# A change to a kernel

A Trainium2 kernel in raw Bass. Each change is traced through the code before it is run; then its result is given, and at the end why.

## The inputs

From the reference program:

~~~python
D_MODEL = 2048
BATCH = 1
SEQ = 256
DEPTH = 1
DEC_BATCH = 8
DEC_SEQ = 8
PAST_LEN = 2048
PAGE_SIZE = 128
HG_HEADS = 8
HG_DK = 128
HG_DV = 128
HG_WIDTH = HG_HEADS * HG_DV
HG_CHUNK = 64
DA_HEADS = 8
DA_DH = 64
DA_DV = 2 * DA_DH
DA_WIDTH = DA_HEADS * DA_DV
N_BUCKETS = 32
REL_MAX_DISTANCE = 128
Q_BLOCK = 128
D_FF = ((8 * D_MODEL // 3 + 255) // 256) * 256
RMS_EPS = 1e-6
NEG_INF = -1e30
_IN_SIZES = (HG_HEADS * HG_DK, HG_HEADS * HG_DK, HG_WIDTH, HG_WIDTH,
             2 * DA_HEADS * DA_DH, 2 * DA_HEADS * DA_DH, DA_WIDTH, D_MODEL, D_MODEL)
IN_SPLIT_POINTS = tuple(int(s) for s in np.cumsum(_IN_SIZES)[:-1])
N_IN = int(sum(_IN_SIZES))
kernel_name = 'hgrn2_diffattn_gated_hybrid_step'
_drawn_inputs = setup_inputs
def setup_inputs(seed: int = 0) -> dict:
    key = jax.random.key(seed)
    ks = jax.random.split(key, 26)
    n_pages = PAST_LEN // PAGE_SIZE
    n_used = DEC_BATCH * n_pages
    n_pool = n_used + max(1, n_used // 4)
    f32 = jnp.float32
    def nrm(k, shape, scale):
        return jax.random.normal(k, shape, f32) * scale
    def gain(k, shape):
        return 1.0 + 0.02 * jax.random.normal(k, shape, f32)
    page_table = jax.random.permutation(ks[5], n_pool)[:n_used].reshape(DEC_BATCH, n_pages).astype(jnp.int32)
    return {
        'x_prompt': nrm(ks[0], (BATCH, SEQ, D_MODEL), 1.0),
        'x_sample': nrm(ks[1], (DEC_BATCH, DEC_SEQ, D_MODEL), 1.0),
        'cache_k': nrm(ks[2], (DEPTH, n_pool, PAGE_SIZE, 2 * DA_HEADS, DA_DH), 1.0),
        'cache_v': nrm(ks[3], (DEPTH, n_pool, PAGE_SIZE, DA_HEADS, DA_DV), 1.0),
        'state_hgrn': nrm(ks[4], (DEPTH, DEC_BATCH, HG_HEADS, HG_DK, HG_DV), 0.5),
        'page_table': page_table,
        'norm_mix_pre': gain(ks[6], (DEPTH, D_MODEL)),
        'norm_mix_post': gain(ks[7], (DEPTH, D_MODEL)),
        'norm_ffn_pre': gain(ks[8], (DEPTH, D_MODEL)),
        'norm_ffn_post': gain(ks[9], (DEPTH, D_MODEL)),
        'w_in': nrm(ks[10], (DEPTH, D_MODEL, N_IN), D_MODEL ** -0.5),
        'hg_lb_logits': nrm(ks[11], (DEPTH + 1, HG_HEADS * HG_DK), 0.1),
        'hg_norm_w': gain(ks[12], (DEPTH, HG_DV)),
        'da_lambda_q1': nrm(ks[13], (DEPTH, DA_DH), 0.1),
        'da_lambda_k1': nrm(ks[14], (DEPTH, DA_DH), 0.1),
        'da_lambda_q2': nrm(ks[15], (DEPTH, DA_DH), 0.1),
        'da_lambda_k2': nrm(ks[16], (DEPTH, DA_DH), 0.1),
        'da_subln_w': gain(ks[17], (DEPTH, DA_DV)),
        'rel_bias_table': nrm(ks[18], (N_BUCKETS, 2 * DA_HEADS), 0.5),
        'w_branch_hg': nrm(ks[19], (DEPTH, HG_WIDTH, D_MODEL), HG_WIDTH ** -0.5),
        'w_branch_da': nrm(ks[20], (DEPTH, DA_WIDTH, D_MODEL), DA_WIDTH ** -0.5),
        'w_out': nrm(ks[21], (DEPTH, D_MODEL, D_MODEL), D_MODEL ** -0.5),
        'w_ffn_up': nrm(ks[22], (DEPTH, D_MODEL, 2 * D_FF), D_MODEL ** -0.5),
        'w_ffn_down': nrm(ks[23], (DEPTH, D_FF, D_MODEL), D_FF ** -0.5),
    }
def setup_inputs(seed=0):
    import zlib
    import numpy as np
    out = dict(_drawn_inputs(seed))
    spreads = {}
    factors = {'norm_mix_post': 3.429,
     'norm_ffn_pre': 3.44,
     'norm_ffn_post': 4.814,
     'hg_norm_w': 6.201,
     'da_subln_w': 4.38}
    for name, (base, spread) in spreads.items():
        noise = np.random.default_rng([zlib.crc32(name.encode()), seed]).standard_normal(out[name].shape)
        drawn = base * np.exp(spread * noise) if base else spread * noise
        out[name] = jnp.asarray(drawn.astype(out[name].dtype))
    for name, factor in factors.items():
        out[name] = (out[name] * factor).astype(out[name].dtype)
    return out
~~~

## The kernel

This version passes the check below. Parts that the changes do not touch are left out, as marked.

~~~python
from contextlib import ExitStack
import concourse.bass as bass
from concourse import mybir
ALU = mybir.AluOpType
ACT = mybir.ActivationFunctionType
AX_X = mybir.AxisListType.X
F32 = mybir.dt.float32
F32R = mybir.dt.float32r
I32 = mybir.dt.int32
P = 128
D_MODEL, D_FF = 2048, 5632
SEQ, NB, NQ = 256, 8, 8
T = SEQ + NB * NQ
HEADS, MAPS, DH, DV = 8, 16, 64, 128
PAGE, PAGES, POOL = 128, 16, 160
PAST = PAGE * PAGES
CHUNK, CHUNKS = 64, T // 64
# ... lines 18 to 20 left out
LAM_INIT = 0.2
SCALE = DH ** -0.5
KT = D_MODEL // P
FT_N = D_FF // P
RAW, HALVES = 8, 4
# ... lines 26 to 38 left out
        self.slot = slots
        self.use, self.ahead = {}, {}
        seen, held = [0] * RING, dict(ahead)
        for item, slot in slots.items():
# ... lines 43 to 67 left out
class Steps:
# ... lines 69 to 74 left out
    def done(self, ins, name):
        assert self.names[self.next] == name, (self.names[self.next], name)
        self.next += 1
        ins.then_inc(self.sem, 1)
    def last(self, rnd):
        return self.at(rnd, self.names[-1])
def build(nc, xT, ck, cv, st, pt, w_in, w_hg, w_da, w_out, w_up, w_dn, nrm, hgw, lbl, lamv,
          table, c_ident, c_scan, c_causal, c_own, c_pick, c_hot, c_coef,
          y_T, k_T, v_T, h_p, h_s):
    with ExitStack() as ctx:
        def sb(name, shape, dt=F32, where=None):
# ... lines 86 to 96 left out
        nrm_w = sb("nrm_w", [P, 4, KT])
# ... lines 98 to 105 left out
        o_all = sb("o_all", [P, KT, T])
        o_hg, o_da = o_all[:, 0:HEADS, :], o_all[:, HEADS:, :]
        stage = [sb(f"stage{j}", [P, 4, T]) for j in range(2)]
        ps = ctx.enter_context(nc.psum_tensor("ps", [P, 8, 512], F32))
# ... lines 110 to 113 left out
        x_hi = sb("x_hi", [P, KT, T], F32R, at_in)
        x_lo = sb("x_lo", [P, KT, T], F32R, at_in)
# ... lines 116 to 125 left out
        x_raw = sb("x_raw", [P, KT, T], F32, at_x)
# ... lines 127 to 195 left out
        m_hi = sb("m_hi", [P, KT, T], F32R, at_branch)
        m_lo = sb("m_lo", [P, KT, T], F32R, at_branch)
        br_hi = [x_hi[:, 0:HEADS, :], sb("br_hi1", [P, HEADS, T], F32R, at_branch)]
        br_lo = [x_hi[:, HEADS:, :], sb("br_lo1", [P, HEADS, T], F32R, at_branch)]
        G4 = [gates[:, 0], gates[:, 1], stage[0][:, :, :], stage[1][:, :, :]]
# ... lines 201 to 206 left out
        h2_hi = sb("h2_hi", [P, KT, T], F32R)
        h2_lo = sb("h2_lo", [P, KT, T], F32R)
# ... lines 209 to 212 left out
        hidden = sb("hidden", [P, FT_N, T])
        hid_hi = [sb(f"hid_hi{j}", [P, T], F32R) for j in range(HALVES)]
        hid_lo = [sb(f"hid_lo{j}", [P, T], F32R) for j in range(HALVES)]
# ... lines 216 to 228 left out
        u_act = Steps(sem("u_act"), "h0 s0 h1 s1 h2 s2 h3 s3 h4 s4 h5 s5 h6 s6 lb_e lam_e h7 s7 root")
# ... lines 230 to 237 left out
        h_pe = Steps(sem("h_pe"), "scores vk i_t kd_t a ds o_s0 pd_t pv o ds_s", 1)
# ... lines 239 to 254 left out
        d_act = Steps(sem("d_act"), "h6 hh sq rt dh0 dh1")
        d_vec = Steps(sem("d_vec"), "l6 hl r n dl0 dl1")
        b_act = Steps(sem("b_act"), "e0 e1 e2 e3 hi0 hi1")
        b_vec = Steps(sem("b_vec"), "yh0 yh1 yd0 sum0 lo0 yd1 sum1 lo1")
# ... lines 259 to 261 left out
        m_vec = Steps(sem("m_vec"), "part sum", 1)
# ... lines 263 to 265 left out
        e_act = Steps(sem("e_act"), "rt ha rs h0 h1 sq0 h2 h3 sq1 h4 h5 sq2 h6 h7 sq3 rt2")
# ... lines 267 to 274 left out
        t_act = Steps(sem("t_act"), "q0 w0 q1 w1 q2 w2 q3 w3 q4 w4 q5 w5 q6 w6 q7 w7")
# ... lines 276 to 282 left out
        def w_granule(w, q, n):
            return w.rearrange("s q p n -> q s p n")[q][bass.ds(n, 1)].rearrange("a p n -> (a p) n")
        def load(sp, r, slot, src, first=False):
            if not first:
                sp.wait_ge(lo_ready, r - RAW + 1)
            sp.dma_start(raw[slot][:, :], src).then_inc(raw_landed[slot], 16)
        def split_hi(act, r, slot, use, first=False):
            act.wait_ge(raw_landed[slot], 16 * (use + MORE[slot]))
            if not first:
                act.wait_ge(granule_used, r - HALVES + 1)
            act.activation(w_hi[slot % HALVES][:, :], raw[slot][:, :], ACT.Copy).then_inc(hi_ready, 1)
        def split_lo(dve, r, slot, q=None):
            half = (slot if q is None else q) % HALVES
            dve.wait_ge(hi_ready, r + 1)
            dve.tensor_tensor(w_lo[half][:, :], raw[slot][:, :],
                              w_hi[half][:, :].bitcast(F32), ALU.subtract).then_inc(lo_ready, 1)
        def first_hi(act, r, slot, use):
            act.wait_ge(raw_landed[slot], 16 * use)
            if not isinstance(r, int) or r >= HALVES:
                act.wait_ge(granule_used, r - HALVES + 1)
            act.activation(w_hi[slot % HALVES][:, :], raw[slot][:, :], ACT.Copy).then_inc(hi_ready, 1)
# ... lines 304 to 309 left out
        def round_hi(act, r, kind, q):
            d = 8 * FIRST + 16 * r + (8 if kind == "D" else 0) + q
            act.wait_ge(*landed(r, (kind, q)))
            act.wait_ge(granule_used, d - HALVES + 1)
            act.activation(w_hi[q % HALVES][:, :], raw[ring_of(r).slot[kind, q]][:, :], ACT.Copy).then_inc(hi_ready, 1)
# ... lines 315 to 320 stand in the diff
            wl = w_lo[slot % HALVES][:, :].rearrange("p (c m k) -> p c m k", c=2, m=4)
            for m in range(4):
                if q == 0:
                    free(m)
# ... lines 325 to 341 stand in the diff
        def entry_products(pe, q):
            def xh(c):
                return x_hi[:, 2 * q + c, :]
            pe.wait_ge(u_act.sem, u_act.at(0, f"h{q}"))
            pe.wait_ge(hi_ready, q + 1)
            half_products(pe, w_hi[q % HALVES][:, :], xh, 0, q == 0, False)
            pe.wait_ge(u_vec.sem, u_vec.at(0, f"l{q}"))
            half_products(pe, w_hi[q % HALVES][:, :], lambda c: x_lo[:, 2 * q + c, :], 0, False, False)
            pe.wait_ge(lo_ready, q + 1)
            half_products(pe, w_lo[q % HALVES][:, :], xh, 0, False, q == 7).then_inc(granule_used, 1)
        def in_products(pe, r, q, free, bank=0):
            products(pe, r, q, lambda c: x_hi[:, 2 * q + c, :], lambda c: x_lo[:, 2 * q + c, :], bank, q, 8, free)
# ... lines 354 to 365 left out
        def last_sums(pe, src, last, bank, at):
            for c in range(2):
                token_sums(pe, c, last, bank, at, start=False, stop=True)
            token_sums(pe, 2, src, bank, at, start=True, stop=False)
            return token_sums(pe, 2, last, bank, at, start=False, stop=True)
        def token_roots(act, bank, at):
            act.activation(root[:, 0:2], ps[:, bank:bank + 2, at], ACT.Sqrt, scale=1.0 / D_MODEL, bias=eps_c[:, 0:1])
# ... lines 373 to 388 left out
        def head_loads(pool, h):
            pool.wait_ge(h_pe.sem, h_pe.at(h - 1, "vk"))
            pool.wait_ge(h_vec.sem, h_vec.at(h - 1, "nmax"))
            for dst, tile in ((mq, DQT), (mk, DKT), (mv, DVT)):
                pool.dma_start(dst[:, :], uT[bass.ds(tile + h, 1)].rearrange("a p t -> (a p) t")).then_inc(head_landed, 16)
# ... lines 394 to 397 left out
        def state_load(pool, h):
            pool.wait_ge(h_vec.sem, h_vec.at(h, "nmax"))
            pool.dma_start(s0[:, :, :], st.rearrange("b h p v -> h p b v")[
                bass.ds(h, 1)].rearrange("a p b v -> (a p) b v")).then_inc(s0_landed, 16)
        def read_set(dve, s, to, stored, bank=0):
            dve.wait_ge(stage_free, stored)
            for m in range(4):
                bank_ready(dve, s, m, 8 * s + 8)
                dve.tensor_tensor(stage[to][:, m, :], ps[:, bank + m, 0:T], rs_all[:, :], ALU.mult).then_inc(set_out, 1)
# ... lines 407 to 410 left out
        def act_head(act, q, h):
            x = stage[0]
            if q == 1:
                h_act.begin()
                act.wait_ge(set_out, 4 * hg_set(h) + 2)
                act.wait_ge(h_pool.sem, h_pool.last(h - 1))
# ... lines 417 to 455 left out
        def vec_head(dve, q, h):
# ... lines 457 to 504 left out
            def new_state(b, bank):
                for k in range(4 * b, 4 * b + 4):
                    last = SEQ + NQ * k + NQ - 1
# ... lines 508 to 519 left out
            if q == 6:
                dve.wait_ge(h_pe.sem, h_pe.at(h, "o_s0"))
                chain(dve.tensor_copy(state[:, 0, :], ps[:, 4, 0:DV]), "st1")
                for c in range(1, 4):
                    last = CHUNK * c + CHUNK - 1
# ... lines 525 to 536 left out
        def pe_head(pe, q, h):
# ... lines 538 to 545 left out
            if q == 0:
                h_pe.begin()
                pe.wait_ge(head_landed, HEAD_LOADS * (h + 1))
                pe.wait_ge(v_vec.sem, v_vec.last(h - 1))
# ... lines 550 to 607 left out
        def store_set(pool, s, at, tile):
            pool.wait_ge(set_out, 4 * s + 4)
            pool.dma_start(uT[bass.ds(tile, 4)].rearrange("c p t -> p c t"), stage[at][:, :, :]).then_inc(u_stored, 16)
# ... lines 611 to 770 left out
        def turn(pe, r):
            pe.wait_ge(k_act.sem, k_act.at(r, "p"))
            pe.wait_ge(h_vec.sem, h_vec.last(r))
# ... lines 774 to 810 left out
        def act_gates(act, r):
            act_pages(act, r, "q")
            for q in range(1, 8):
# ... lines 814 to 816 left out
                    act_pages(act, r, "silu")
                if q in (3, 5, 7):
# ... lines 819 to 825 stand in the diff
                round_hi(act, r, "D", q)
                if q == 2:
# ... lines 828 to 840 left out
        def act_last(act):
# ... lines 842 to 847 left out
            round_hi(act, r, "D", 2)
            act_pages(act, r, "pn")
# ... lines 850 to 856 stand in the diff
            act_pages(act, r, "ot")
        def vec_gates(dve, r):
# ... lines 859 to 889 left out
            read_set(dve, hg_set(r + 1), 0, SETS_U + 1)
            vec_pages(dve, r, "o")
# ... lines 892 to 899 stand in the diff
            low(0, 6, "l6")
            round_lo(dve, r, "D", 0)
# ... lines 902 to 912 left out
            dve.wait_ge(d_act.sem, d_act.at(0, "hh"))
# ... lines 914 to 966 left out
        def pool_round(pool, r):
# ... lines 968 to 974 left out
            pool.dma_start(v_new[:, :], v_rows.rearrange("(b q) h d -> b q (h d)", q=NQ)[
                bass.ds(r, 1)].rearrange("a q d -> (a q) d")).then_inc(v_n_landed, 16)
# ... lines 977 to 980 left out
        half = [slice(0, 4), slice(4, 8)]
# ... lines 982 to 989 left out
        def act_gate_in(act, i, b):
            if b == 0:
                b_act.begin()
            act.wait_ge(gate_landed[b], 16 * i + 16)
            b_act.done(act.activation(G4[b], G4[b], ACT.Sigmoid), f"e{b}")
# ... lines 995 to 1001 stand in the diff
                if i and k == 2:
                    act_merged(act, i - 1, 1)
                if i and k in (3, 6):
                    act_gate_in(act, i, k // 3 - 1)
                if i == 0 and k == 8:
# ... lines 1007 to 1013 stand in the diff
                if k in (10, 11):
                    act_gate_in(act, i, k - 8)
                if k == 13:
                    act_merged(act, i, 0)
        def act_samples(act):
            act.wait_ge(v_vec.sem, v_vec.at(NB - 1, "o"))
            d_act.done(act.activation(s_smp.rearrange("p (h t) -> p h t", h=HEADS), o_da[:, :, SEQ:], ACT.Square), "sq")
# ... lines 1021 to 1023 left out
            d_act.done(act.activation(s_smp.rearrange("p (b t) -> p b t", b=4), ps[:, 0:4, T:T + P], ACT.Sqrt,
                                      scale=1.0 / DV, bias=eps_c[:, 0:1]), "rt")
        def vec_gated(dve, i, part, e, granules):
            b, bank = 2 * (part == "yd") + e, 4 * e
            dve.wait_ge(b_act.sem, b_act.at(i, f"e{b}"))
            dve.wait_ge(granule_used, R_BRANCH + 16 * i + granules)
            b_vec.done(dve.tensor_tensor(G4[b], ps[:, bank:bank + 4, 0:T], G4[b], ALU.mult), f"{part}{e}")
        def vec_merge(dve, i, e):
            vec_gated(dve, i, "yd", e, 12 + 4 * e)
            dve.wait_ge(b_vec.sem, b_vec.at(i, f"yd{e}"))
            b_vec.done(dve.tensor_tensor(G4[e], G4[e], G4[2 + e], ALU.add), f"sum{e}")
# ... lines 1035 to 1042 stand in the diff
                if i and k == 1:
                    vec_merge(dve, i - 1, 1)
                if i and k == 2:
                    vec_merged(dve, i - 1, 1)
                if k == (5 if i else 8):
                    b_vec.begin()
# ... lines 1049 to 1056 left out
                    vec_merge(dve, i, 0)
                if k == 14:
# ... lines 1059 to 1066 stand in the diff
            dve.wait_ge(d_act.sem, d_act.at(0, "rt"))
            d_vec.done(dve.reciprocal(s_smp[:, :], s_smp[:, :]), "r")
            dve.wait_ge(d_vec.sem, d_vec.at(0, "r"))
            d_vec.done(dve.scalar_tensor_tensor(
                o_da[:, :, SEQ:], o_da[:, :, SEQ:], hg_w[:, 1:2], s_smp.rearrange("p (h t) -> p h t", h=HEADS),
                ALU.mult, ALU.mult), "n")
            dve.wait_ge(d_vec.sem, d_vec.at(0, "n"))
        def pe_branch(pe, i, k):
            r, b, e, q = R_BRANCH + 16 * i + k, k // 8, k // 4 % 2, k % 4
            def free(m):
                if b:
                    if m == 0:
                        pe.wait_ge(b_vec.sem, b_vec.at(i, f"yh{e}"))
                elif i:
                    if m == 0:
                        pe.wait_ge(b_vec.sem, b_vec.at(i - 1, f"yd{e}"))
# ... lines 1083 to 1086 left out
            if i == 0 and k in (0, 3):
                pe.wait_ge(d_vec.sem, d_vec.at(0, "hl" if k else "l6"))
            if i == 0 and k in (8, 10):
                pe.wait_ge(d_vec.sem, d_vec.at(0, f"dl{k // 2 - 4}"))
            products(pe, r, r % RAW, lambda c: br_hi[b][:, 2 * q + c, :], lambda c: br_lo[b][:, 2 * q + c, :],
                     4 * e, q, 4, free, by_bank=False)
            if i == 0 and k == 4:
                pe.wait_ge(d_act.sem, d_act.at(0, "sq"))
# ... lines 1095 to 1097 left out
        def pool_gates(pool, i):
            if i == 0:
                pool.wait_ge(v_vec.sem, v_vec.last(LAST))
            for b in (0, 2, 1, 3):
                if i and b < 2:
                    pool.wait_ge(b_vec.sem, b_vec.at(i - 1, f"lo{b}"))
# ... lines 1104 to 1107 left out
        def act_last_out(act):
            s = BLOCKS - 1
            root_table(act)
            for m in range(4):
                bank_ready(act, SETS_IN + s, m, R_OUT + 8 * s + 8)
                if m == 0:
                    act.wait_ge(m_vec.sem, m_vec.at(s - 1, "part"))
# ... lines 1115 to 1121 left out
        def act_set_out(act, s):
# ... lines 1123 to 1129 left out
            act.wait_ge(m_vec.sem, m_vec.at(s - 1, "part"))
            act.sem_inc(passed, 1)
            m_act.done(act.activation(stage[1][:, :, :], mixed[:, bass.ds(4 * s, 4), :], ACT.Square), "sq")
        def vec_set_out(dve, s):
            m_vec.begin()
            dve.wait_ge(m_act.sem, m_act.at(s, "sq"))
            vec_squares(dve, stage[1], m_vec, s, "part", "sum")
        def vec_squares(dve, buf, st, rnd, part, total):
            st.done(dve.tensor_reduce(sq_part[:, :], buf[:, :, :].rearrange("p m t -> p t m"), AX_X, ALU.add), part)
            dve.wait_ge(st.sem, st.at(rnd, part))
            st.done(dve.tensor_tensor(sq_sum[:, :], sq_sum[:, :], sq_part[:, :], ALU.add), total)
            dve.wait_ge(st.sem, st.at(rnd, total))
        def act_out_set(act, s, first=False):
            for q in range(8):
                split_hi(act, R_OUT + 8 * s + q, q, R_OUT // 8 + s + 1)
                if q == 1:
                    act_merged(act, 1, 1) if first else act_set_out(act, s - 1)
        def vec_out_set(dve, s, first=False):
            for q in range(8):
                split_lo(dve, R_OUT + 8 * s + q, q)
                if first and q == 1:
                    vec_merge(dve, 1, 1)
                if first and q == 2:
                    vec_merged(dve, 1, 1)
                if not first and q == 3:
                    vec_set_out(dve, s - 1)
        TOGETHER = 2
        def pe_last_set(pe):
# ... lines 1158 to 1161 left out
            for m in range(4):
                for q in qs:
                    wh = w_hi[q % HALVES][:, :].rearrange("p (c m k) -> p c m k", c=2, m=4)
# ... lines 1165 to 1173 stand in the diff
                    mm.then_inc(set_done, 1)
        def pe_out_set(pe, s, first=False, upto=8):
            for q in range(upto):
                if first and q in (0, 6):
                    pe.wait_ge(b_vec.sem, b_vec.at(1, "lo1" if q else "lo0"))
                def free(m):
                    if not first:
                        pe.wait_ge(m_act.sem, m_act.at(s - 1, f"c{m}"))
                products(pe, R_OUT + 8 * s + q, q, lambda c: m_hi[:, 2 * q + c, :], lambda c: m_lo[:, 2 * q + c, :],
                         0, q, 8, free)
        HB = D_FF // 512
        FIRST_UP = ([(q, part) for q in range(6) for part in range(2)]
                    + [(q, part) for part in range(2) for q in range(6, 8)])
# ... lines 1187 to 1189 left out
        def act_hidden(act, j, at=0):
# ... lines 1191 to 1198 left out
        def e_act_root(act):
            act.wait_ge(e_pe2.sem, e_pe2.at(0, "ss"))
            e_act.done(act.activation(rs_ffn[:, :].rearrange("p (b t) -> p b t", b=2), ps[:, 0:2, T:T + T // 2],
                                      ACT.Sqrt, scale=1.0 / D_MODEL, bias=eps_c[:, 0:1]), "rt2")
# ... lines 1203 to 1205 left out
        def vec_hidden(dve, j, at=0):
# ... lines 1207 to 1219 left out
        def vec_silu(dve, j):
            dve.wait_ge(f_act.sem, f_act.at(j, "e"))
            f_vec.done(dve.tensor_tensor(stage[0][:, :, :], stage[0][:, :, :], stage[1][:, :, :], ALU.mult), "gs")
            dve.wait_ge(f_vec.sem, f_vec.at(j, "gs"))
        squares = hidden[:, FT_N - KT:FT_N, :]
        def vec_ffn_squares(dve, part):
# ... lines 1226 to 1229 left out
            dve.wait_ge(e_act.sem, e_act.at(0, f"sq{part + 1}"))
            add((0, 4), (4 * part + 4, 4 * part + 8), f"t{part}")
            if part == 2:
                add((0, 2), (2, 4), "t3")
                add((0, 1), (1, 2), "sum")
        def up_half(pe, w, x, q, part, first, last):
# ... lines 1236 to 1242 stand in the diff
            dve.wait_ge(granule_used, R_UP + 16 * j + 16)
            f_vec.done(times_root(dve, stage[1], 4), "u")
            dve.wait_ge(f_vec.sem, f_vec.at(j, "u"))
            f_vec.done(dve.tensor_tensor(hidden[:, bass.ds(4 * j, 4), :], stage[0][:, :, :], stage[1][:, :, :],
                                         ALU.mult), "act")
            dve.wait_ge(f_vec.sem, f_vec.at(j, "act"))
        def up_products(pe, r, slot, q, part, free):
            products(pe, r, slot, lambda c: h2_hi[:, 2 * q + c, :], lambda c: h2_lo[:, 2 * q + c, :],
                     4 * part, q, 8, free, by_bank=False)
# ... lines 1252 to 1257 left out
        def pe_first_hidden(pe):
            pe.wait_ge(lo_ready, R_UP + 1)
            wh, wl = (w[0][:, :].rearrange("p (c m k) -> p c m k", c=2, m=4) for w in (w_hi, w_lo))
# ... lines 1261 to 1271 stand in the diff
                    continue
                if i == 1:
                    pe.wait_ge(e_act.sem, e_act.at(0, "rs"))
                pe.wait_ge(lo_ready, R_UP + i + 1)
                pe.wait_ge(e_act.sem, e_act.at(0, f"h{q}"))
                wh, wl = w_hi[i % HALVES][:, :], w_lo[i % HALVES][:, :]
                up_half(pe, wh, h2_hi, q, part, q == 0, False)
                up_half(pe, wl, h2_hi, q, part, False, False)
                pe.wait_ge(e_vec.sem, e_vec.at(0, f"l{q}"))
                up_half(pe, wh, h2_lo, q, part, False, q == 7).then_inc(granule_used, 1)
# ... lines 1282 to 1291 left out
        def down(eng, do, end=None):
# ... lines 1293 to 1351 left out
        def sync_rest(sp):
            for k in range(IN_LAST, 32):
                if k < IN_LAST + RAW:
                    freed(sp, LAST, RING_LAST.held[k % RAW])
                load(sp, R_BRANCH + k, k % RAW, branch_w(k // 16, k % 16), first=k < IN_LAST + RAW)
# ... lines 1357 to 1359 left out
            for i, (q, part) in enumerate(FIRST_UP):
                load(sp, R_UP + i, i % 8, w_granule(w_up, q, HB * part))
# ... lines 1362 to 1364 left out
            down(sp, lambda pas, k, r, slot, use, q: load(sp, r, slot, w_dn[pas][
                bass.ds(k, 1)].rearrange("a p n -> (a p) n")))
# ... lines 1367 to 1372 left out
        def act_rest(act):
# ... lines 1374 to 1376 left out
            act_out_set(act, 0, first=True)
# ... lines 1378 to 1382 left out
            act.wait_ge(e_pe.sem, e_pe.at(0, "ss"))
            e_act.done(token_roots(act, 4, 0), "rt")
# ... lines 1385 to 1396 stand in the diff
                if b < 7:
                    split_up(act, 2 * b + 2)
                if b % 2:
                    k = 2 * b - 2
                    e_act.done(act.activation(squares[:, k:k + 4, :], o_all[:, k:k + 4, :], ACT.Square), f"sq{b // 2}")
# ... lines 1402 to 1409 left out
            def granule(pas, k, r, slot, use, q):
                act.wait_ge(raw_landed[slot], 16 * (use + MORE[slot]))
# ... lines 1412 to 1418 stand in the diff
                if pas and q == 2:
                    act_out_sq(act)
# ... lines 1421 to 1427 left out
            for b, bank in enumerate(Y_BANKS):
                act.wait_ge(y_pe.sem, y_pe.at(0, f"p{b}"))
                a, e = Y_PARTS[b]
                y_act.done(act.activation(ffn[:, a:e, :], ps[:, bank:bank + e - a, 0:T], ACT.Copy), f"y{b}")
                act.wait_ge(y_act.sem, y_act.at(0, f"y{b}"))
                store_y(act, b)
        def vec_rest(dve):
# ... lines 1435 to 1440 left out
            vec_out_set(dve, 0, first=True)
# ... lines 1442 to 1449 left out
            dve.wait_ge(e_act.sem, e_act.at(0, "rt"))
# ... lines 1451 to 1453 left out
            def scaled(g):
                return dve.scalar_tensor_tensor(mixed[:, g, :], mixed[:, g, :], nrm_w[:, 1, g:g + 1],
                                                ps[:, 6, 0:T] if g < 2 else rs_mix[:, :], ALU.mult, ALU.mult)
# ... lines 1457 to 1464 stand in the diff
                chain(plus_x(2 * b, 2 * b + 2), f"x{b}")
            for g, which in ((0, "a"), (1, "0")):
                chain(scaled(g), "n" + which)
                chain(plus_x(g, g + 1), "x" + which)
            for g, which in ((0, "a"), (1, "0")):
                dve.wait_ge(e_act.sem, e_act.at(0, "h" + which))
                e_vec.done(low_half(g), "l" + which)
            split_lo(dve, R_UP + 2, 2)
            dve.wait_ge(e_act.sem, e_act.at(0, "rs"))
            new_x(1)
            for b in range(1, 8):
                if b < 7:
                    new_x(b + 1)
                dve.wait_ge(e_act.sem, e_act.at(0, f"h{b}"))
# ... lines 1479 to 1488 left out
            dve.wait_ge(e_act.sem, e_act.at(0, "rt2"))
# ... lines 1490 to 1492 left out
            vec_hidden(dve, 1, 2)
            with dve.Fori(2, HB) as j:
# ... lines 1495 to 1502 stand in the diff
                    vec_up(dve, HB - 1)
                    dve.memset(sq_sum[:, :], 0.0).then_inc(sums_zero, 1)
# ... lines 1505 to 1513 left out
            for b, (a, e) in enumerate(Y_PARTS):
                if a >= 8:
                    dve.wait_ge(t_act.sem, t_act.at(0, f"w{e - 9}"))
                scaled = dve.tensor_tensor(ffn[:, a:e, :], ffn[:, a:e, :],
                                           ps[:, 0:1, 0:T].broadcast_to([P, e - a, T]), ALU.mult)
                if b < len(Y_BANKS):
                    y_vec.done(scaled, f"n{b}")
                else:
                    chain(scaled, f"m{b}", y_vec)
                    y_vec.done(dve.tensor_tensor(ffn[:, a:e, :], o_all[:, a:e, :], ffn[:, a:e, :], ALU.add), f"y{b}")
        def pe_rest(pe):
            for k in range(IN_LAST, 32):
                pe_branch(pe, k // 16, k % 16)
            pe_out_set(pe, 0, first=True)
# ... lines 1528 to 1538 left out
            pe_first_hidden(pe)
            with pe.Fori(1, HB) as j:
                pe_hidden(pe, j)
# ... lines 1542 to 1548 stand in the diff
                    if not pas and q == 0 and m in (0, 4):
                        pe.wait_ge(f_vec.sem, f_vec.at(HB - 1, "u" if m else "g"))
                    c = slice(P * m, P * m + P)
                    add = dict(start=False, stop=q > 3, skip_group_check=q > 3)
                    pe.matmul(ps[:, m, 0:T], wh[:, c], xh, **dict(add, start=q == 0))
                    pe.matmul(ps[:, m, 0:T], wl[:, c], xh, **add)
                    ins = pe.matmul(ps[:, m, 0:T], wh[:, c], xl, **dict(add, stop=q >= 3))
# ... lines 1556 to 1558 left out
            def down_end(pas, k, r, slot, use, q):
                if q < 11:
                    return
                pe.wait_ge(lo_ready, r + 1)
                for m in range(8):
# ... lines 1564 to 1570 stand in the diff
                        ins = pe.matmul(ps[:, m, 0:T], w_hi[at][:, c], xl, **add)
                        if m == 7:
# ... lines 1573 to 1578 left out
            def x_part(b):
                for g in range(Y_PARTS[b][1] - Y_PARTS[b][0]):
                    pe.matmul(ps[:, Y_BANKS[b] + g, 0:T], ident[:, :], o_all[:, 2 * b + g, :], start=True, stop=True)
            pe.matmul(ps[:, 4, 0:T], ident[:, :], o_all[:, 0, :], start=True, stop=True)
            pe.wait_ge(t_act.sem, t_act.at(0, "q7"))
            y_pe.done(last_sums(pe, sq_sum, stage[1][:, 3, :], 0, T), "ss")
            pe.matmul(ps[:, 5, 0:T], ident[:, :], o_all[:, 1, :], start=True, stop=True)
            pe.matmul(ps[:, 2, 0:T], ident[:, :], o_all[:, 2, :], start=True, stop=True)
            pe.wait_ge(y_vec.sem, y_vec.at(0, "rs"))
            y_pe.done(spread_roots(pe, 0), "rs")
            pe.matmul(ps[:, 3, 0:T], ident[:, :], o_all[:, 3, :], start=True, stop=True)
# ... lines 1590 to 1601 left out
        def pool_rest(pool):
            for i in range(2):
                pool_gates(pool, i)
            pool.wait_ge(d_vec.sem, d_vec.at(0, "dl1"))
            pool.dma_start(o_all[:, :, :], xT.rearrange("c p t -> p c t")).then_inc(x_back, 16)
        @block.sync
        def _(sp):
            sp.dma_start(nrm_w[:], nrm).then_inc(gain_landed, 16)
            for q in range(8):
                sp.dma_start(x_raw[:, 2 * q:2 * q + 2, :], xT[2 * q:2 * q + 2].rearrange("c p t -> p c t")).then_inc(x_landed[q], 16)
                load(sp, q, q, w_granule(w_in, q, 0), first=True)
# ... lines 1613 to 1622 left out
        def _(act):
# ... lines 1624 to 1626 left out
            act.activation(lam_s[:, 6:7], eps_c[:, 0:1], ACT.Copy)
            act.wait_ge(gain_landed, 16)
# ... lines 1629 to 1635 stand in the diff
                    act.wait_ge(u_vec.sem, u_vec.at(0, f"a{q - 2}"))
                u_act.done(act.activation(x_sq[q and 1 + q % 2][:, :, :], x_raw[:, 2 * q:2 * q + 2, :], ACT.Square), f"s{q}")
# ... lines 1638 to 1645 left out
            u_act.done(act.activation(rs_all[:, :], ps[:, 7, 0:T], ACT.Sqrt, scale=1.0 / D_MODEL, bias=eps_c[:, 0:1]), "root")
            def set_hi(n, first=0):
                for q in range(first, 8):
# ... lines 1649 to 1652 left out
            for n in range(SETS_U - 1, FIRST):
# ... lines 1654 to 1656 left out
                act.activation(v_all[:, 512 * v:512 * v + 512], ps[0:NB * NQ, 4 + v, :], ACT.Copy).then_inc(new_v_kept, 1)
# ... lines 1658 to 1665 left out
        def _(dve):
# ... lines 1667 to 1676 left out
            def lower_bounds():
                dve.wait_ge(const_landed, CONSTS)
                chain(dve.tensor_tensor(lb_t[:, 2, :], lb_t[:, 0, :], lb_t[:, 1, :], ALU.max), "lb_max")
                dve.tensor_tensor(lb_t[:, 3, :], lb_t[:, 0, :], lb_t[:, 2, :], ALU.subtract)
                u_vec.done(dve.tensor_tensor(lb_t[:, 4, :], lb_t[:, 1, :], lb_t[:, 2, :], ALU.subtract), "lb_d")
                lam4 = lam_in[:, :, :].rearrange("p (a b) d -> p b a d", b=2)
                chain(dve.tensor_tensor(lam_p[:, :, :], lam4[:, 0], lam4[:, 1], ALU.mult), "lam_p")
                u_vec.done(dve.tensor_reduce(lam_s[:, 0:2], lam_p[:, :, :], AX_X, ALU.add), "lam_d")
            def lower_bounds_end():
# ... lines 1686 to 1688 left out
                chain(dve.tensor_tensor(lb, lb_t[:, 3, :], lb_t[:, 5, :], ALU.mult), "lb")
                u_vec.done(dve.tensor_scalar(omlb, lb, -1.0, 1.0, ALU.mult, ALU.add), "omlb")
                u_vec.done(dve.memset(aT[:, :], 0.0), "aT")
                chain(dve.tensor_tensor(lam_s[:, 4:5], lam_s[:, 2:3], lam_s[:, 3:4], ALU.subtract), "lam1")
                chain(dve.tensor_scalar(lam_s[:, 5:6], lam_s[:, 4:5], LAM_INIT, None, ALU.add), "lam2")
                u_vec.done(dve.tensor_scalar(neg_lam[:, :], lam_s[:, 5:6], -1.0, None, ALU.mult), "neg")
                chain(dve.scalar_tensor_tensor(cf[:, :], lam_s[:, 5:6], coef[:, 1:2], coef[:, 0:1],
                                               ALU.mult, ALU.add), "cf")
# ... lines 1697 to 1704 stand in the diff
                    dve.wait_ge(u_act.sem, u_act.at(0, f"s{q}"))
                    chain(dve.tensor_tensor(x_sq[0][:, :, :], x_sq[0][:, :, :], x_sq[1 + q % 2][:, :, :], ALU.add), f"a{q}")
# ... lines 1707 to 1717 left out
            def set_lo(n, at, first=0, bank=0):
                for q in range(first, 8):
                    if q == max(first, 2):
# ... lines 1721 to 1774 left out
        def _(pool):
# ... lines 1776 to 1794 left out
            pool.dma_start(near[:, :], bass.AP(bias_rows.tensor, P - 1, rows + [[BIAS_L - 1, NQ], [1, NEAR]])).then_inc(mix_landed, 16)
            pool.dma_start(far[:, :], bass.AP(bias_rows.tensor, 0, rows + [[BIAS_L, NQ], [1, 2]])).then_inc(mix_landed, 16)
# ... lines 1797 to 1812 left out
def kernel(**inputs):
# ... lines 1814 to 1817 left out
    def cols(v):
# ... lines 1819 to 1823 left out
    hq, hf, hi, ho, dq, dk, dv, gh, gd = np.split(np.arange(w_in.shape[1]), np.cumsum([1024] * 7 + [2048]))
# ... lines 1825 to 1884 left out
~~~

## The check

Each version is built for the chip and then run in the instruction-level simulator with its race detector on. The run must end, and the outputs must be finite and agree with the reference within bounds. A version can fail by a data race, a semaphore race, a deadlock, NaN or inf, wrong values, a read of memory that it has not written, or a refusal by the build. The simulator fills memory that was never written with NaN and refuses most reads of bytes that still belong to an earlier tile.

## Change 1, to the kernel above

~~~diff
--- before.py
+++ after.py
@@ -315,6 +315,16 @@
         def round_lo(dve, r, kind, q):
             d = 8 * FIRST + 16 * r + (8 if kind == "D" else 0) + q
             split_lo(dve, d, ring_of(r).slot[kind, q], q)
+        def paired(cols):
+            return cols.rearrange("p (a b) -> p b a", a=2)
+        def in_halves(tile):
+            if len(tile.shape) == 2:
+                return tile.rearrange("p (a b) -> p a b", a=2)
+            return tile.rearrange("p k (a b) -> p k a b", a=2)
+        def by_parity(tokens):
+            if len(tokens.shape) == 2:
+                return tokens.rearrange("p (b a) -> p a b", a=2)
+            return tokens.rearrange("p k (b a) -> p k a b", a=2)
         def products(pe, r, slot, xh, xl, bank, q, nq, free, by_bank=True):
             pe.wait_ge(lo_ready, r + 1)
             wh = w_hi[slot % HALVES][:, :].rearrange("p (c m k) -> p c m k", c=2, m=4)
@@ -325,17 +335,17 @@
                 out = ps[:, bank + m, 0:T]
                 for c in range(2):
                     first, last = q == 0 and c == 0, q == nq - 1 and c == 1
-                    pe.matmul(out, wh[:, c, m, :], xh(c), start=first, stop=False)
-                    pe.matmul(out, wl[:, c, m, :], xh(c), start=False, stop=False)
-                    mm = pe.matmul(out, wh[:, c, m, :], xl(c), start=False, stop=last)
+                    pe.matmul(out, wh[:, c, m, :], paired(xh(c)), start=first, stop=False)
+                    pe.matmul(out, wl[:, c, m, :], paired(xh(c)), start=False, stop=False)
+                    mm = pe.matmul(out, wh[:, c, m, :], paired(xl(c)), start=False, stop=last)
                 if by_bank and q == nq - 1 and m < 3:
                     mm.then_inc(set_done, 1)
             mm.then_inc(granule_used, 1)
         def half_products(pe, w, x, bank, first, last):
             for m in range(4):
                 for c in range(2):
-                    mm = pe.matmul(ps[:, bank + m, 0:T], w.rearrange("p (c m k) -> p c m k", c=2, m=4)[:, c, m, :], x(c),
-                                   start=first and c == 0, stop=last and c == 1)
+                    mm = pe.matmul(ps[:, bank + m, 0:T], w.rearrange("p (c m k) -> p c m k", c=2, m=4)[:, c, m, :],
+                                   paired(x(c)), start=first and c == 0, stop=last and c == 1)
                 if last and bank == 0 and m < 3:
                     mm.then_inc(set_done, 1)
             return mm
@@ -819,7 +829,7 @@
                     act_pages(act, r, f"g{q // 2 - 1}")
                 if q == 5 and isinstance(r, int):
                     act.wait_ge(granule_used, 8 * FIRST + 16 * r + 3)
-                    d_act.done(act.activation(br_hi[0][:, 0:6, :], o_hg[:, 0:6, :], ACT.Copy), "h6")
+                    d_act.done(act.activation(in_halves(br_hi[0][:, 0:6, :]), by_parity(o_hg[:, 0:6, :]), ACT.Copy), "h6")
         def act_round(act, r):
             act_gates(act, r)
             for q in range(8):
@@ -850,7 +860,7 @@
             act_pages(act, r, "rt")
             round_hi(act, r, "D", 3)
             act.wait_ge(k_vec.sem, k_vec.at(r, "og"))
-            d_act.done(act.activation(br_hi[0][:, 6:8, :], o_hg[:, 6:8, :], ACT.Copy), "hh")
+            d_act.done(act.activation(in_halves(br_hi[0][:, 6:8, :]), by_parity(o_hg[:, 6:8, :]), ACT.Copy), "hh")
             for k in (4, 5):
                 branch_hi(act, 0, k)
             act_pages(act, r, "o")
@@ -892,8 +902,8 @@
         def vec_last(dve):
             r = LAST
             def low(a, b, name):
-                d_vec.done(dve.tensor_tensor(br_lo[0][:, a:b, :], o_hg[:, a:b, :], br_hi[0][:, a:b, :].bitcast(F32),
-                                             ALU.subtract), name)
+                d_vec.done(dve.tensor_tensor(in_halves(br_lo[0][:, a:b, :]), by_parity(o_hg[:, a:b, :]),
+                                             in_halves(br_hi[0][:, a:b, :].bitcast(F32)), ALU.subtract), name)
             vec_gates(dve, r)
             dve.wait_ge(d_act.sem, d_act.at(0, "h6"))
             dve.wait_ge(granule_used, 8 * FIRST + 16 * r + 7)
@@ -995,7 +1005,7 @@
         def act_merged(act, i, e):
             j = 4 * (2 * i + e)
             act.wait_ge(b_vec.sem, b_vec.at(i, f"sum{e}"))
-            b_act.done(act.activation(m_hi[:, j:j + 4, :], G4[e], ACT.Copy), f"hi{e}")
+            b_act.done(act.activation(in_halves(m_hi[:, j:j + 4, :]), by_parity(G4[e]), ACT.Copy), f"hi{e}")
         def act_pair(act, i):
             for k in range(8 if i == 0 else 0, 16):
                 branch_hi(act, i, k)
@@ -1007,7 +1017,7 @@
                     act_gate_in(act, 0, 0)
                     for b in range(2):
                         act.wait_ge(d_vec.sem, d_vec.at(0, "n"))
-                        d_act.done(act.activation(br_hi[1][:, half[b], :], o_da[:, half[b], :], ACT.Copy,
+                        d_act.done(act.activation(in_halves(br_hi[1][:, half[b], :]), by_parity(o_da[:, half[b], :]), ACT.Copy,
                                                   scale=1.0 - LAM_INIT), f"dh{b}")
                 if i == 0 and k == 9:
                     act_gate_in(act, 0, 1)
@@ -1035,8 +1045,8 @@
         def vec_merged(dve, i, e):
             j = 4 * (2 * i + e)
             dve.wait_ge(b_act.sem, b_act.at(i, f"hi{e}"))
-            b_vec.done(dve.tensor_tensor(m_lo[:, j:j + 4, :], G4[e], m_hi[:, j:j + 4, :].bitcast(F32), ALU.subtract),
-                       f"lo{e}")
+            b_vec.done(dve.tensor_tensor(in_halves(m_lo[:, j:j + 4, :]), by_parity(G4[e]),
+                                         in_halves(m_hi[:, j:j + 4, :].bitcast(F32)), ALU.subtract), f"lo{e}")
         def vec_pair(dve, i):
             for k in range(8 if i == 0 else 0, 16):
                 branch_lo(dve, i, k)
@@ -1059,8 +1069,8 @@
                     vec_merged(dve, i, 0)
         def vec_da_low(dve, b):
             dve.wait_ge(d_act.sem, d_act.at(0, f"dh{b}"))
-            d_vec.done(dve.scalar_tensor_tensor(br_lo[1][:, half[b], :], o_da[:, half[b], :], 1.0 - LAM_INIT,
-                                                br_hi[1][:, half[b], :].bitcast(F32), ALU.mult, ALU.subtract), f"dl{b}")
+            d_vec.done(dve.scalar_tensor_tensor(in_halves(br_lo[1][:, half[b], :]), by_parity(o_da[:, half[b], :]), 1.0 - LAM_INIT,
+                                                in_halves(br_hi[1][:, half[b], :].bitcast(F32)), ALU.mult, ALU.subtract), f"dl{b}")
         def vec_samples(dve):
             for k in (6, 7):
                 branch_lo(dve, 0, k)
@@ -1165,9 +1175,9 @@
                     wl = w_lo[q % HALVES][:, :].rearrange("p (c m k) -> p c m k", c=2, m=4)
                     for c in range(2):
                         k, last = 2 * q + c, q == 7 and c == 1
-                        pe.matmul(ps[:, m, 0:T], wh[:, c, m, :], m_hi[:, k, :], start=False, stop=False)
-                        pe.matmul(ps[:, m, 0:T], wl[:, c, m, :], m_hi[:, k, :], start=False, stop=False)
-                        mm = pe.matmul(ps[:, m, 0:T], wh[:, c, m, :], m_lo[:, k, :], start=False, stop=last)
+                        pe.matmul(ps[:, m, 0:T], wh[:, c, m, :], paired(m_hi[:, k, :]), start=False, stop=False)
+                        pe.matmul(ps[:, m, 0:T], wl[:, c, m, :], paired(m_hi[:, k, :]), start=False, stop=False)
+                        mm = pe.matmul(ps[:, m, 0:T], wh[:, c, m, :], paired(m_lo[:, k, :]), start=False, stop=last)
                     if m == 3:
                         mm.then_inc(granule_used, 1)
                 if m < 3:
@@ -1236,7 +1246,7 @@
             w4 = w.rearrange("p (c m k) -> p c m k", c=2, m=4)
             for m in range(4):
                 for c in range(2):
-                    mm = pe.matmul(ps[:, 4 * part + m, 0:T], w4[:, c, m, :], x[:, 2 * q + c, :],
+                    mm = pe.matmul(ps[:, 4 * part + m, 0:T], w4[:, c, m, :], paired(x[:, 2 * q + c, :]),
                                    start=first and c == 0, stop=last and c == 1)
             return mm
         def vec_up(dve, j):
@@ -1261,11 +1271,11 @@
             for c in range(2):
                 pe.wait_ge(e_act.sem, e_act.at(0, "h0" if c else "ha"))
                 for m in range(4):
-                    pe.matmul(ps[:, m, 0:T], wh[:, c, m, :], h2_hi[:, c, :], start=c == 0, stop=False)
-                    pe.matmul(ps[:, m, 0:T], wl[:, c, m, :], h2_hi[:, c, :], start=False, stop=False)
+                    pe.matmul(ps[:, m, 0:T], wh[:, c, m, :], paired(h2_hi[:, c, :]), start=c == 0, stop=False)
+                    pe.matmul(ps[:, m, 0:T], wl[:, c, m, :], paired(h2_hi[:, c, :]), start=False, stop=False)
                 pe.wait_ge(e_vec.sem, e_vec.at(0, "l0" if c else "la"))
                 for m in range(4):
-                    mm = pe.matmul(ps[:, m, 0:T], wh[:, c, m, :], h2_lo[:, c, :], start=False, stop=False)
+                    mm = pe.matmul(ps[:, m, 0:T], wh[:, c, m, :], paired(h2_lo[:, c, :]), start=False, stop=False)
             mm.then_inc(granule_used, 1)
             for i, (q, part) in enumerate(FIRST_UP):
                 if i == 0:
@@ -1385,12 +1395,12 @@
             for b in range(8):
                 if b == 0:
                     act.wait_ge(e_vec.sem, e_vec.at(0, "xa"))
-                    e_act.done(act.activation(h2_hi[:, 0, :], o_all[:, 0, :], ACT.Copy, scale=nrm_w[:, 2, 0:1]), "ha")
+                    e_act.done(act.activation(in_halves(h2_hi[:, 0, :]), by_parity(o_all[:, 0, :]), ACT.Copy, scale=nrm_w[:, 2, 0:1]), "ha")
                     act.wait_ge(e_vec.sem, e_vec.at(0, "n0"))
                     e_act.done(act.activation(rs_mix[:, :], ps[:, 6, 0:T], ACT.Copy), "rs")
                 act.wait_ge(e_vec.sem, e_vec.at(0, f"x{b}"))
                 for g in range(max(2 * b, 1), 2 * b + 2):
-                    ins = act.activation(h2_hi[:, g, :], o_all[:, g, :], ACT.Copy, scale=nrm_w[:, 2, g:g + 1])
+                    ins = act.activation(in_halves(h2_hi[:, g, :]), by_parity(o_all[:, g, :]), ACT.Copy, scale=nrm_w[:, 2, g:g + 1])
                 e_act.done(ins, f"h{b}")
                 if b:
                     split_up(act, 2 * b + 1)
@@ -1412,7 +1422,8 @@
                 act.wait_ge(granule_used, r - HALVES + 1)
                 if q == 4:
                     act.wait_ge(f_vec.sem, f_vec.at(HB - 1, "act"))
-                act.activation(hid_hi[slot % HALVES][:, :], hidden[:, bass.ds(k, 1), :].rearrange("p a t -> p (a t)"), ACT.Copy)
+                act.activation(in_halves(hid_hi[slot % HALVES][:, :]),
+                               by_parity(hidden[:, bass.ds(k, 1), :].rearrange("p a t -> p (a t)")), ACT.Copy)
                 act.activation(w_hi[slot % HALVES][:, :], raw[slot][:, :], ACT.Copy).then_inc(hi_ready, 1)
                 if pas and q == 1:
                     act_out(act)
@@ -1457,8 +1468,8 @@
             def plus_x(a, e):
                 return dve.tensor_tensor(o_all[:, a:e, :], o_all[:, a:e, :], mixed[:, a:e, :], ALU.add)
             def low_half(g):
-                return dve.scalar_tensor_tensor(h2_lo[:, g, :], o_all[:, g, :], nrm_w[:, 2, g:g + 1],
-                                                h2_hi[:, g, :].bitcast(F32), ALU.mult, ALU.subtract)
+                return dve.scalar_tensor_tensor(in_halves(h2_lo[:, g, :]), by_parity(o_all[:, g, :]), nrm_w[:, 2, g:g + 1],
+                                                in_halves(h2_hi[:, g, :].bitcast(F32)), ALU.mult, ALU.subtract)
             def new_x(b):
                 scaled(2 * b)
                 chain(scaled(2 * b + 1), f"n{b}")
@@ -1495,8 +1506,9 @@
                 vec_hidden(dve, j)
             def granule(pas, k, r, slot, use, q):
                 dve.wait_ge(hi_ready, r + 1)
-                dve.tensor_tensor(hid_lo[slot % HALVES][:, :], hidden[:, bass.ds(k, 1), :].rearrange("p a t -> p (a t)"),
-                                  hid_hi[slot % HALVES][:, :].bitcast(F32), ALU.subtract)
+                dve.tensor_tensor(in_halves(hid_lo[slot % HALVES][:, :]),
+                                  by_parity(hidden[:, bass.ds(k, 1), :].rearrange("p a t -> p (a t)")),
+                                  in_halves(hid_hi[slot % HALVES][:, :].bitcast(F32)), ALU.subtract)
                 dve.tensor_tensor(w_lo[slot % HALVES][:, :], raw[slot][:, :],
                                   w_hi[slot % HALVES][:, :].bitcast(F32), ALU.subtract).then_inc(lo_ready, 1)
                 if not pas and q == 1:
@@ -1542,7 +1554,7 @@
             def down_granule(pas, k, r, slot, use, q):
                 pe.wait_ge(lo_ready, r + 1)
                 wh, wl = w_hi[slot % HALVES], w_lo[slot % HALVES]
-                xh, xl = hid_hi[slot % HALVES][:, :], hid_lo[slot % HALVES][:, :]
+                xh, xl = paired(hid_hi[slot % HALVES][:, :]), paired(hid_lo[slot % HALVES][:, :])
                 for m in range(8):
                     if pas and q == 0:
                         pe.wait_ge(g_act.sem, g_act.at(0, f"c{m}"))
@@ -1564,7 +1576,7 @@
                     c = slice(P * m, P * m + P)
                     for back in range(MERGED - 1, -1, -1):
                         at = (slot - back) % HALVES
-                        xh, xl = hid_hi[at][:, :], hid_lo[at][:, :]
+                        xh, xl = paired(hid_hi[at][:, :]), paired(hid_lo[at][:, :])
                         add = dict(start=False, stop=True, skip_group_check=True)
                         pe.matmul(ps[:, m, 0:T], w_hi[at][:, c], xh, **add)
                         pe.matmul(ps[:, m, 0:T], w_lo[at][:, c], xh, **add)
@@ -1629,7 +1641,7 @@
             for q in range(8):
                 act.wait_ge(x_landed[q], 16)
                 for g in (2 * q, 2 * q + 1):
-                    ins = act.activation(x_hi[:, g, :], x_raw[:, g, :], ACT.Copy, scale=nrm_w[:, 0, g:g + 1])
+                    ins = act.activation(in_halves(x_hi[:, g, :]), by_parity(x_raw[:, g, :]), ACT.Copy, scale=nrm_w[:, 0, g:g + 1])
                 u_act.done(ins, f"h{q}")
                 first_hi(act, q, q, 1)
                 if q > 2:
@@ -1697,8 +1709,8 @@
             for q in range(8):
                 dve.wait_ge(u_act.sem, u_act.at(0, f"h{q}"))
                 for g in (2 * q, 2 * q + 1):
-                    ins = dve.scalar_tensor_tensor(x_lo[:, g, :], x_raw[:, g, :], nrm_w[:, 0, g:g + 1],
-                                                   x_hi[:, g, :].bitcast(F32), ALU.mult, ALU.subtract)
+                    ins = dve.scalar_tensor_tensor(in_halves(x_lo[:, g, :]), by_parity(x_raw[:, g, :]), nrm_w[:, 0, g:g + 1],
+                                                   in_halves(x_hi[:, g, :].bitcast(F32)), ALU.mult, ALU.subtract)
                 u_vec.done(ins, f"l{q}")
                 split_lo(dve, q, q)
                 if q:
~~~

### Trace

1. Hunks in order.
- New helpers `paired`, `in_halves`, `by_parity`, which are views only.
- `products`: moving operands become `paired(xh(c))` and `paired(xl(c))`; output `ps[:, bank + m, 0:T]`.
- `half_products`: the same on `x(c)`.
- `act_gates` "h6": write of `br_hi[0][:, 0:6]`. `act_last` "hh": write of `br_hi[0][:, 6:8]`.
- `vec_last` `low`: write of `br_lo[0]`, read of `br_hi[0]`.
- `act_merged`: `m_hi`. `act_pair` "dh": `br_hi[1]`. `vec_merged`: `m_lo`. `vec_da_low`: `br_lo[1]`.
- `pe_last_set`: moving `m_hi`, `m_lo`. `up_half`: moving `h2_hi`/`h2_lo`. `pe_first_hidden`: the same for c = 0, 1.
- `act_rest`: writes of `h2_hi` and `hid_hi`. `vec_rest`: `h2_lo` and `hid_lo`.
- `down_granule`, `down_end`: moving `hid_hi`, `hid_lo`.
- Entry: writes of `x_hi` and `x_lo`. No semaphore, buffer or bank is added.

2. The permutation. T = 256 + 64 = 320, so each half is 160 elements. `in_halves` gives `[a, b]` the position 160a + b. `by_parity` uses `(b a)`, so `[a, b]` is token 2b + a. After a write, position 160a + b holds token 2b + a:
- position 0: token 0
- position 1: token 2
- position 159: token 318
- position 160: token 1
- position 319: token 319

`paired` splits as `(a b)` and iterates b, then a, so the stream reads positions 0, 160, 1, 161, ..., 159, 319. Those are tokens 0, 1, 2, 3, ..., 318, 319. The middle pair at b = 80 reads positions 80 and 240, tokens 160 and 161. PSUM column n again receives token n, so `ps[:, m, 0:T]` keeps its order for every later reader. Had one view used the other grouping, the two permutations would not cancel; here `paired` and `in_halves` share `(a b)`, which settles the algebra.

3. Are low halves subtracted against the right high halves? In `low`, destination and second input are both `in_halves`, and the first is `by_parity(o_hg)`. At `[a, b]` this is token 2b + a minus the rounding stored for that token. The same three-view form stands in `vec_merged`, `vec_da_low`, `low_half`, the `hid_lo` instruction and the `x_lo` instruction. The bitcast keeps 4-byte elements, so the split is unchanged. The pairs match.

4. Could an access now touch bytes outside the range its wait covered? Each view permutes inside one row of T. For `br_hi[0][:, 6:8, :]` the byte set is rows 6 and 7, as before. `paired` has steps 1 (160 counts) and 160 (2 counts), last position 159 + 160 = 319, inside the row. `by_parity` ends at 2·159 + 1 = 319. The overlays (`br_hi[0]` and `br_lo[0]` in `x_hi`, the `at_branch` tiles) receive the same bytes at the same points as before. The old waits therefore cover them: "h6" still waits on `granule_used`, `low` still waits on "h6", and the PE still waits on "l6" and "hl". No new race arises from extents.

5. Is each writer paired with a permuted reader?
- `x_hi`/`x_lo`: `entry_products` passes lambdas to `half_products`, which applies `paired`; `in_products` passes them to `products`.
- `br_*`: `pe_branch` goes through `products` for both b = 0 and b = 1.
- `m_*`: `pe_out_set` through `products`, `pe_last_set` in its own hunk.
- `h2_*`: `up_products` through `products`, `up_half` and `pe_first_hidden` in theirs. In the latter, c = 0 is written as "ha" and c = 1 as "h0", both by changed lines.
- `hid_*`: `down_granule` and `down_end`.

Every printed reader is covered.

6. Are there partial writers of these tiles? "h6" covers rows 0 to 5 and "hh" 6 and 7; "dh0" and "dh1" cover `half[0]` and `half[1]`. `h2_hi` is written at g = 0, then g = 1 for b = 0, then 2b and 2b + 1 up to 15. `m_hi` is written at j = 0, 4, 8, 12. All go through `in_halves`, and both halves of each row are filled, so no row is left in token order or unwritten.

7. Is any permuted tile read by a token slice? A slice `SEQ:` of `x_hi` would now name positions 256 to 319, tokens 193, 195, ..., 319, which is wrong. Printed slices by token include `o_da[:, :, SEQ:]`, `SEQ + NQ * k + NQ - 1` and `ps[:, 0:4, T:T + P]`; the first and third are not permuted tiles. The place of concern is `v_all[:, 512 * v:512 * v + 512]` from `ps[0:NB * NQ, 4 + v, :]`, where tokens lie on partitions. Its PE side is left out. It could be a transpose of a projected set or a product with `x_hi` as the stationary operand. The printed lines show V tiles also stored in `uT` at `DVT`, so projected V in token order exists through `read_set`. The deciding line is left out and this stays a residual risk.

8. Ranks of the new views. `len(tile.shape) == 2` holds for `x_hi[:, g, :]`, `hid_hi[...][:, :]` and the flattened `hidden` slice. `G4[e]` is a 3-D view (`gates[:, 0]` or `gates[:, 1]`). The three-dimensional form gives `[P, 6, 2, 160]`: partition plus three free dims. The Trainium skill's DVE scalar-operand page describes `s3s3d3_tt` as three 3-D patterns, and its SBUF page says partitions come from dim 0 with later dims as element steps. The by-parity source has steps 320, 1, 2, which is three pairs and fits. For two-dimensional tiles there are two. For `hidden[:, bass.ds(k, 1), :]` the register sits only in the offset and the added split acts on a contiguous 320.

9. Is the PE operand legal? The moving operand is `[P, 160, 2]`, 320 columns against 320 output columns, under 512 and in one bank. The output remains a contiguous `[P, 320]`, so the shapes differ in rank but not in count. The innermost step is 160 elements with an even count of 2. Starts are 4-byte aligned. The Trainium skill does not say that a float32r moving operand needs a unit inner step; its TensorE page bounds the moving size only. The strided read costs speed, since each element hits a new 16-byte line, but not values. Acceptance of the strided float32r operand by the build stays open.

10. Writers for float32r: `x_hi` and the rest are still written by an ACTIVATE or a subtraction with a float32r output, because `rearrange` keeps the dtype. Input reads use `.bitcast(F32)` before `in_halves`. The rounding is unchanged.

11. Accumulation flags. `start` and `stop` expressions are verbatim in every hunk. In `products`, q = 0, c = 0 opens and q = nq - 1, c = 1 closes. Sum order per element is the same, so values are bit-equal in the token columns. `then_inc` placement is unchanged, so `granule_used`, `set_done` and `hi_ready` keep their counts; no deadlock arises.

12. Weighing. Algebra, byte extents, reader coverage and counts all close. Two matters remain: an unseen stationary use of `x_hi` (wrong values), and a build rule on the inner step of float32r moving operands (refusal). Neither is shown by a printed line. The riskiest new access is `paired(xh(c))` in `products`, and it closes on `in_halves(x_hi[:, g, :])` written from `by_parity(x_raw[:, g, :])`. The forecast is a pass.

Verdict before the run: it passes the check (chance of passing: 66 in 100).

### Result

The version was refused by the build.

~~~text
AssertionError: scalar_tensor_tensor: in0 lowers to [[5120, 128], [320, 4], [1, 2], [2, 160]], which has 3 free dimensions of more than one element; the compiler back end takes at most two besides the partition dimension (contiguous dimensions merge: slice or rearrange the operand so that they do, or issue one scalar_tensor_tensor per outer index) (the compiler back end: "ScalarTensorTensor instruction requires 2D or 3D inputs")
  line 1745, in _: vec_rest(dve)
  line 1448, in vec_rest: vec_pair(dve, i)
  line 1060, in vec_pair: vec_da_low(dve, 0)
  line 1072, in vec_da_low: d_vec.done(dve.scalar_tensor_tensor(in_halves(br_lo[1][:, half[b], :]), by_parity(o_da[:, half[b], :]), 1.0 - LAM_INIT,
~~~

## Trying a fix

The build refuses the `scalar_tensor_tensor` in `vec_da_low`, reached from `vec_pair` with `b` = 0. The refused `in0` is `by_parity(o_da[:, half[b], :])`: 5120 = 16 · 320 is the partition step of `o_all`, `[320, 4]` the four heads, `[1, 2]` the parity and `[2, 160]` the tokens. None of these free dimensions merge, so three remain where this instruction takes two. The old rows were contiguous and merged; the changed line split each row. Step 8 allowed three pairs from the `tensor_tensor` layout, which does not govern this instruction. Rewriting `in_halves` would not help, because its operands already merge. A repair must issue one instruction per head and complete `dl{b}` once, on the last. The other changed `scalar_tensor_tensor` lines, `low_half` and the `x_lo` write, already take one row each.

~~~diff
--- before.py
+++ after.py
@@ -1070,6 +1070,8 @@
         def vec_da_low(dve, b):
             dve.wait_ge(d_act.sem, d_act.at(0, f"dh{b}"))
-            d_vec.done(dve.scalar_tensor_tensor(in_halves(br_lo[1][:, half[b], :]), by_parity(o_da[:, half[b], :]), 1.0 - LAM_INIT,
-                                                in_halves(br_hi[1][:, half[b], :].bitcast(F32)), ALU.mult, ALU.subtract), f"dl{b}")
+            for g in range(4 * b, 4 * b + 4):
+                ins = dve.scalar_tensor_tensor(in_halves(br_lo[1][:, g, :]), by_parity(o_da[:, g, :]), 1.0 - LAM_INIT,
+                                               in_halves(br_hi[1][:, g, :].bitcast(F32)), ALU.mult, ALU.subtract)
+            d_vec.done(ins, f"dl{b}")
         def vec_samples(dve):
             for k in (6, 7):
~~~

Each `in0` becomes `[1, 2]` and `[2, 160]`, two free dimensions. The four rows equal `half[b]`, and one increment per `b` keeps the counts of `d_vec`; the `x_lo` loop likewise signals only on its last row. The refusal may have hidden others: the matmuls with `paired` float32r operands are likely built later, `vec_merged` keeps three free dimensions in a `tensor_tensor`, and a left-out token-order reader of `x_hi` would give wrong values. These keep the chance moderate to good. Chance of passing: 72 in 100.

The patched version passed the check.

The run confirms that four one-head instructions, with the increment on the last, pass the check; the patched version was not run on a chip. The patch cures the fault. It keeps the whole permutation and gives up only the single instruction per half. The forecast's build order for the matmuls was a guess at left-out lines; the run shows only that the `paired` operands are accepted. The try's sentence that a repair must issue one instruction per head is too strict: one instruction per parity over the four heads would also leave each operand at most two free dimensions. The printed code shows no other place to mend.

## Why change 1 failed

The rule that decides the case is the build's own, stated in the message: after contiguous dimensions merge, a `scalar_tensor_tensor` operand may keep at most two free dimensions of more than one element. Merging needs the inner run to span exactly the outer step. With unpermuted tokens each row did, so even a slice of four heads counted as one run.

On a chip. The build refuses this version, so no program exists and nothing reaches a chip.

The trace in hindsight. Step 8 went wrong. It took three step pairs as the limit for these Vector operands, from `s3s3d3_tt`, without asking whether `scalar_tensor_tensor` shares that limit. The step also did not sort the changed calls by opcode. Doing so isolates `vec_da_low` as the changed `scalar_tensor_tensor` with a multi-row slice, beside the one-row `low_half` and `x_lo` sites. Step 3 named `vec_da_low`, but only to match low halves with high halves.

Step 12 then ranked only an unseen `x_hi` use and the float32r inner step as open, and wrongly called `paired(xh(c))` the riskiest access. The patched version keeps the `paired` operands, so the build accepted that step. If the left-out lines hold a stationary use of `x_hi`, it caused no failure in that version either.

To carry over. When a change splits or permutes the free axis of operands, count the free dimensions of more than one element left after contiguous ones merge, per operand and per opcode. Here `scalar_tensor_tensor` takes at most two, while `tensor_tensor` and `activation` calls with three were accepted.
